# Prompt cross-attention context product moved from plain fp32 to a three-term fp32r split, with new operand buffers and hand-offs

A Trainium2 kernel in raw Bass, reviewed for correctness before it was run.

## The reference

~~~python
import math
import jax
import jax.numpy as jnp
from jax import lax
import numpy as np
D_MODEL = 2048
BATCH = 1
SEQ = 512
DEPTH = 1
DEC_BATCH = 8
DEC_SEQ = 4
PAST_LEN = 4096
PAGE_SIZE = 128
MIX_A = D_MODEL // 2
MIX_B = D_MODEL - MIX_A
GDN_HEADS = 8
GDN_DK = MIX_A // GDN_HEADS
GDN_DV = MIX_A // GDN_HEADS
QK_W = GDN_HEADS * GDN_DK
QKV_W = 2 * QK_W + GDN_HEADS * GDN_DV
CONV_W = 4
CHUNK = 64
POOL_WINDOWS = (2, 4, 8, 16)
POOL_GROUPS = len(POOL_WINDOWS)
POOL_CH = MIX_B // POOL_GROUPS
POOL_BUF = max(POOL_WINDOWS) - 1
N_MEM = 256
X_HEADS = 4
X_HEAD_DIM = D_MODEL // X_HEADS
EPS = 1e-6
COL_ZA = QKV_W
COL_A = COL_ZA + GDN_HEADS * GDN_DV
COL_B = COL_A + GDN_HEADS
COL_U = COL_B + GDN_HEADS
COL_ZB = COL_U + MIX_B
IN_COLS = COL_ZB + MIX_B
kernel_name = "hymba_gdn_pool_memxattn_step"
def rmsnorm(x, g):
    xf = x.astype(jnp.float32)
    y = xf * lax.rsqrt(jnp.mean(xf * xf, axis=-1, keepdims=True) + EPS) * g.astype(jnp.float32)
    return y.astype(x.dtype)
def l2norm(x):
    xf = x.astype(jnp.float32)
    return xf * lax.rsqrt(jnp.sum(xf * xf, axis=-1, keepdims=True) + EPS)
def short_conv(x, buf, w):
    t_len = x.shape[1]
    ext = jnp.concatenate([buf.astype(x.dtype), x], axis=1)
    y = sum(ext[:, j:j + t_len] * w[j] for j in range(CONV_W))
    return jax.nn.silu(y), ext[:, ext.shape[1] - (CONV_W - 1):]
def gated_delta_rule(q, k, v, g, beta, s0, chunk):
    bsz, t_len, n_h, _ = q.shape
    dv = v.shape[-1]
    n_c = t_len // chunk
    def blocks(a):
        a = a.astype(jnp.float32).reshape((bsz, n_c, chunk, n_h) + a.shape[3:])
        return jnp.moveaxis(a, (1, 3), (0, 2))
    qc, kc, vc, bc = blocks(q), blocks(k), blocks(v), blocks(beta)
    gc = jnp.cumsum(blocks(g), axis=-1)
    kb = kc * bc[..., None]
    vb = vc * bc[..., None]
    idx = jnp.arange(chunk)
    incl = idx[:, None] >= idx[None, :]
    strict = idx[:, None] > idx[None, :]
    diff = gc[..., :, None] - gc[..., None, :]
    decay_incl = jnp.exp(jnp.where(incl, diff, -jnp.inf))
    decay_strict = jnp.where(strict, decay_incl, 0.0)
    low = jnp.einsum('nbhik,nbhjk->nbhij', kb, kc) * decay_strict
    eye = jnp.eye(chunk, dtype=jnp.float32)
    t_inv = lax.linalg.triangular_solve(low + eye, jnp.broadcast_to(eye, low.shape),
                                        left_side=True, lower=True, unit_diagonal=True)
    u = jnp.einsum('nbhij,nbhjv->nbhiv', t_inv, vb)
    w = jnp.einsum('nbhij,nbhjk->nbhik', t_inv, kb * jnp.exp(gc)[..., None])
    a_intra = jnp.einsum('nbhik,nbhjk->nbhij', qc, kc) * decay_incl
    def step(s, xs):
        q_, k_, u_, w_, g_, a_ = xs
        v_new = u_ - jnp.einsum('bhck,bhkv->bhcv', w_, s)
        o = (jnp.einsum('bhck,bhkv->bhcv', q_ * jnp.exp(g_)[..., None], s)
             + jnp.einsum('bhij,bhjv->bhiv', a_, v_new))
        g_last = g_[..., -1]
        k_dec = k_ * jnp.exp(g_last[..., None] - g_)[..., None]
        s = s * jnp.exp(g_last)[..., None, None] + jnp.einsum('bhck,bhcv->bhkv', k_dec, v_new)
        return s, o
    s_fin, o = lax.scan(step, s0.astype(jnp.float32), (qc, kc, u, w, gc, a_intra))
    o = jnp.moveaxis(o, (0, 2), (1, 3)).reshape(bsz, t_len, n_h, dv)
    return o, s_fin
def multiscale_pool(u, buf, pos0, pool_w, pool_scale):
    bsz, t_len, c = u.shape
    ext = jnp.concatenate([buf.astype(u.dtype), u], axis=1)
    cs = jnp.cumsum(ext.astype(jnp.float32), axis=1)
    cs = jnp.concatenate([jnp.zeros((bsz, 1, c), jnp.float32), cs], axis=1)
    pos = pos0 + jnp.arange(t_len)
    outs = []
    for gi, win in enumerate(POOL_WINDOWS):
        sl = slice(gi * POOL_CH, (gi + 1) * POOL_CH)
        hi = cs[:, POOL_BUF + 1:POOL_BUF + 1 + t_len, sl]
        lo = cs[:, POOL_BUF + 1 - win:POOL_BUF + 1 - win + t_len, sl]
        cnt = jnp.minimum(win, pos + 1).astype(jnp.float32)[None, :, None]
        d = (hi - lo) / cnt - u[:, :, sl].astype(jnp.float32)
        outs.append(jnp.einsum('btc,cd->btd', d.astype(u.dtype), pool_w[gi]))
    y = jnp.concatenate(outs, axis=-1) * pool_scale
    return y, ext[:, ext.shape[1] - POOL_BUF:]
def memory_kv(mem, norm_mem, w_ck, w_cv):
    bsz, n_mem, _ = mem.shape
    hm = rmsnorm(mem, norm_mem)
    mk = (hm @ w_ck).reshape(bsz, n_mem, X_HEADS, X_HEAD_DIM)
    mv = (hm @ w_cv).reshape(bsz, n_mem, X_HEADS, X_HEAD_DIM)
    return mk, mv
def hybrid_layer(x, mem_k, mem_v, s0, conv_buf, pool_buf, pos0, chunk,
                 norm_mix, w_in, conv_w, a_log, dt_bias, gdn_norm, pool_w, pool_scale, w_out,
                 norm_cross, w_cq, w_co):
    bsz, t_len, _ = x.shape
    h = rmsnorm(x, norm_mix)
    proj = h @ w_in
    qkv, conv_new = short_conv(proj[..., :QKV_W], conv_buf, conv_w)
    q = l2norm(qkv[..., :QK_W].reshape(bsz, t_len, GDN_HEADS, GDN_DK)) * (GDN_DK ** -0.5)
    k = l2norm(qkv[..., QK_W:2 * QK_W].reshape(bsz, t_len, GDN_HEADS, GDN_DK))
    v = qkv[..., 2 * QK_W:].reshape(bsz, t_len, GDN_HEADS, GDN_DV)
    z_a = proj[..., COL_ZA:COL_A].reshape(bsz, t_len, GDN_HEADS, GDN_DV)
    beta = jax.nn.sigmoid(proj[..., COL_B:COL_U].astype(jnp.float32))
    g = -jnp.exp(a_log.astype(jnp.float32)) * jax.nn.softplus(
        proj[..., COL_A:COL_B].astype(jnp.float32) + dt_bias.astype(jnp.float32))
    o, s_new = gated_delta_rule(q, k, v, g, beta, s0, chunk)
    o_a = (rmsnorm(o.astype(x.dtype), gdn_norm) * jax.nn.silu(z_a)).reshape(bsz, t_len, MIX_A)
    pooled, pool_new = multiscale_pool(proj[..., COL_U:COL_ZB], pool_buf, pos0, pool_w, pool_scale)
    o_b = pooled * jax.nn.silu(proj[..., COL_ZB:])
    x = x + jnp.concatenate([o_a, o_b], axis=-1) @ w_out
    h2 = rmsnorm(x, norm_cross)
    qx = (h2 @ w_cq).reshape(bsz, t_len, X_HEADS, X_HEAD_DIM)
    scores = jnp.einsum('bthd,bmhd->bhtm', qx, mem_k).astype(jnp.float32) * (X_HEAD_DIM ** -0.5)
    probs = jax.nn.softmax(scores, axis=-1).astype(x.dtype)
    ctx = jnp.einsum('bhtm,bmhd->bthd', probs, mem_v).reshape(bsz, t_len, D_MODEL)
    x = x + ctx @ w_co
    return x, s_new, conv_new, pool_new
def setup_inputs(seed: int = 0) -> dict:
    key = jax.random.key(seed)
    ks = jax.random.split(key, 26)
    f32 = jnp.float32
    n_l = DEPTH
    def nrm(k, shape, scale):
        return jax.random.normal(k, shape, f32) * scale
    def gain(k, shape):
        return 1.0 + 0.02 * jax.random.normal(k, shape, f32)
    dt = jnp.exp(jax.random.uniform(ks[11], (n_l, GDN_HEADS), f32, math.log(1e-3), math.log(1e-1)))
    dt_bias = dt + jnp.log(-jnp.expm1(-dt))
    a_log = jnp.log(jax.random.uniform(ks[12], (n_l, GDN_HEADS), f32, 1.0, 16.0))
    return {
        "x_prompt": nrm(ks[0], (BATCH, SEQ, D_MODEL), 1.0),
        "x_sample": nrm(ks[1], (DEC_BATCH, DEC_SEQ, D_MODEL), 1.0),
        "mem_prompt": nrm(ks[2], (BATCH, N_MEM, D_MODEL), 1.0),
        "cache_mem_k": nrm(ks[3], (n_l, DEC_BATCH, N_MEM, X_HEADS, X_HEAD_DIM), 1.0),
        "cache_mem_v": nrm(ks[4], (n_l, DEC_BATCH, N_MEM, X_HEADS, X_HEAD_DIM), 1.0),
        "state_delta": nrm(ks[5], (n_l, DEC_BATCH, GDN_HEADS, GDN_DK, GDN_DV), 0.1),
        "state_conv": nrm(ks[6], (n_l, DEC_BATCH, CONV_W - 1, QKV_W), 1.0),
        "state_pool": nrm(ks[7], (n_l, DEC_BATCH, POOL_BUF, MIX_B), 1.0),
        "norm_mix": gain(ks[8], (n_l, D_MODEL)),
        "w_in": nrm(ks[9], (n_l, D_MODEL, IN_COLS), D_MODEL ** -0.5),
        "conv_w": nrm(ks[10], (n_l, CONV_W, QKV_W), CONV_W ** -0.5),
        "a_log": a_log,
        "dt_bias": dt_bias,
        "gdn_norm": gain(ks[13], (n_l, GDN_DV)),
        "pool_w": nrm(ks[14], (n_l, POOL_GROUPS, POOL_CH, POOL_CH), POOL_CH ** -0.5),
        "pool_scale": gain(ks[15], (n_l, MIX_B)),
        "w_out": nrm(ks[16], (n_l, D_MODEL, D_MODEL), D_MODEL ** -0.5),
        "norm_mem": gain(ks[17], (n_l, D_MODEL)),
        "norm_cross": gain(ks[18], (n_l, D_MODEL)),
        "w_cq": nrm(ks[19], (n_l, D_MODEL, D_MODEL), D_MODEL ** -0.5),
        "w_ck": nrm(ks[20], (n_l, D_MODEL, D_MODEL), D_MODEL ** -0.5),
        "w_cv": nrm(ks[21], (n_l, D_MODEL, D_MODEL), D_MODEL ** -0.5),
        "w_co": nrm(ks[22], (n_l, D_MODEL, D_MODEL), D_MODEL ** -0.5),
        "norm_final": gain(ks[23], (D_MODEL,)),
    }
def reference(x_prompt, x_sample, mem_prompt, cache_mem_k, cache_mem_v, state_delta, state_conv,
              state_pool, norm_mix, w_in, conv_w, a_log, dt_bias, gdn_norm, pool_w, pool_scale,
              w_out, norm_mem, norm_cross, w_cq, w_ck, w_cv, w_co, norm_final):
    xp, xs = x_prompt, x_sample
    bp, tp, _ = xp.shape
    ts = xs.shape[1]
    chunk_p = min(CHUNK, tp)
    mk_l, mv_l, dp_l, cp_l, pp_l, ds_l, cs_l, ps_l = [], [], [], [], [], [], [], []
    for l in range(DEPTH):
        lw = dict(norm_mix=norm_mix[l], w_in=w_in[l], conv_w=conv_w[l], a_log=a_log[l],
                  dt_bias=dt_bias[l], gdn_norm=gdn_norm[l], pool_w=pool_w[l],
                  pool_scale=pool_scale[l], w_out=w_out[l], norm_cross=norm_cross[l],
                  w_cq=w_cq[l], w_co=w_co[l])
        mk_p, mv_p = memory_kv(mem_prompt, norm_mem[l], w_ck[l], w_cv[l])
        xp, d_p, c_p, p_p = hybrid_layer(
            xp, mk_p, mv_p,
            jnp.zeros((bp, GDN_HEADS, GDN_DK, GDN_DV), jnp.float32),
            jnp.zeros((bp, CONV_W - 1, QKV_W), xp.dtype),
            jnp.zeros((bp, POOL_BUF, MIX_B), xp.dtype),
            0, chunk_p, **lw)
        xs, d_s, c_s, p_s = hybrid_layer(
            xs, cache_mem_k[l], cache_mem_v[l], state_delta[l], state_conv[l], state_pool[l],
            PAST_LEN, ts, **lw)
        mk_l.append(mk_p); mv_l.append(mv_p); dp_l.append(d_p); cp_l.append(c_p); pp_l.append(p_p)
        ds_l.append(d_s); cs_l.append(c_s); ps_l.append(p_s)
    y_prompt = rmsnorm(xp, norm_final)
    y_sample = rmsnorm(xs, norm_final)
    return (y_prompt, y_sample, jnp.stack(mk_l), jnp.stack(mv_l), jnp.stack(dp_l), jnp.stack(cp_l),
            jnp.stack(pp_l), jnp.stack(ds_l), jnp.stack(cs_l), jnp.stack(ps_l))
_drawn_inputs = setup_inputs
def setup_inputs(seed=0):
    import zlib
    import numpy as np
    out = dict(_drawn_inputs(seed))
    spreads = {}
    factors = {'gdn_norm': 7.543,
     'pool_scale': 8.0,
     'norm_mem': 2.824,
     'norm_cross': 8.0,
     'norm_final': 2.868}
    for name, (base, spread) in spreads.items():
        noise = np.random.default_rng([zlib.crc32(name.encode()), seed]).standard_normal(out[name].shape)
        drawn = base * np.exp(spread * noise) if base else spread * noise
        out[name] = jnp.asarray(drawn.astype(out[name].dtype))
    for name, factor in factors.items():
        out[name] = (out[name] * factor).astype(out[name].dtype)
    return out
~~~

## The kernel before

This version passed the check below.

Parts that the change does not touch are left out, as marked.

~~~python
from contextlib import ExitStack
import numpy as np
import concourse.bass as bass
from concourse import mybir
F32 = mybir.dt.float32
F32R = mybir.dt.float32r
ALU = mybir.AluOpType
ACT = mybir.ActivationFunctionType
AX_X = mybir.AxisListType.X
P = 128
D = 2048
KT = D // P
SEQ = 512
NB, NT = 8, 4
NS = NB * NT
TOK = SEQ + NS
HALF = TOK // 2
HEADS = 8
MEM = 256
XH, XD = 4, 512
DT = XD // P
MIX = 1024
QKV = 3 * MIX
NQKV = QKV // P
COL_A = 4 * MIX
COL_U = COL_A + 2 * HEADS
COL_ZB = COL_U + MIX
WINDOWS = (2, 4, 8, 16)
NG = 4
BUF = 15
EPS = 1e-6
CH = SEQ // P
LEVELS = 7
# ... lines 34 to 37 left out
OWN_BANK = strip_size(0) + strip_size(2)
CSEG = 3 + NT
EXTN = 3 + SEQ + NB * CSEG
YN = EXTN - 3
USEG = BUF + NT
UN = BUF + SEQ + NB * USEG
NTILE = 128
KW = 4
C_ID, C_EPS, C_LNQ, C_ONE, C_INCL, C_OWN, C_UP = 0, 128, 129, 136, 264, 392, 424
NFIRST = C_ONE
T32 = 32
C_SUB = C_UP + T32
C_BLK, C_E16 = C_SUB + P, C_SUB + 2 * P
C_SINCL = C_E16 + BLK
C_SSUB, C_BM = C_SINCL + 32, C_SINCL + 64
C_INV = C_BM + NB
NCONST = C_INV + NG * 16
C_REQ = NCONST
NCONST_ALL = C_REQ + NB * NS
G_MIX, G_MEM, G_CROSS, G_FINAL, G_GDN, G_POOL = 0, 16, 32, 48, 64, 65
NGAIN = 73
NCONV = 4 * NQKV
# ... lines 60 to 89 left out
def build(nc, t):
    with ExitStack() as ctx:
        ARENA, ARENA_END = 16512, 229344
        def sem(name):
            return ctx.enter_context(nc.semaphore(name))
# ... lines 95 to 106 left out
        M_RAW = 0
        M_HIGH = M_RAW + 4 * D
        M_A = M_HIGH + 2 * D
        M_B = M_A + 2 * KT * TOK
        M_C = M_B + KT * TOK
        M_END = (ARENA_END - ARENA) // 32 * 8
# ... lines 113 to 117 left out
        M_LAST = M_END - 64 - 2 * D
# ... lines 119 to 128 left out
        M_W = keep.pos[0]
        M_HIMIX = M_END - KT * TOK
        M_DELTA = M_W + 3400
        M_ROWS = M_END - 576
# ... lines 133 to 135 left out
        pj = ctx.enter_context(nc.psum_tensor("pj", [P, 4, 512], F32))
        dk = ctx.enter_context(nc.psum_tensor("dk", [P, 4, 512], F32))
        xT_d = nc.dram_tensor("xT_scratch", [KT, P, TOK], F32, kind="Internal").ap()
        x2T_d = nc.dram_tensor("x2T_scratch", [KT, P, TOK], F32, kind="Internal").ap()
        kT_d = nc.dram_tensor("kT_scratch", [KT, P, MEM], F32, kind="Internal").ap()
        row_d = nc.dram_tensor("row_scratch", [2, HEADS, TOK], F32, kind="Internal").ap()
# ... lines 142 to 152 left out
        STAGES = ("mem", "head", "pool", "out", "cq", "co")
        FIRST = {"mem": 0, "head": 8, "pool": 16, "out": 20, "cq": 24, "co": 28}
        COUNT = {"mem": 8, "head": 8, "pool": 4, "out": 4, "cq": 4, "co": 4}
# ... lines 156 to 195 left out
        def split_low(dve, stage, j, q):
# ... lines 197 to 201 left out
            lo, w = (low_wide, raw_wide) if is_mem(n) else (low, raw)
            dve.tensor_tensor(lo[q][:], w[q][:], high_of(n, q)[:].bitcast(F32), ALU.subtract).then_inc(lo_split, 1)
        def multiply(pe, stage, j, q, xh, xl, n_tok=TOK, steps=None):
            w = 4 * (FIRST[stage] + j) + q
# ... lines 206 to 250 left out
        MEM_GROUPS, KEY_GROUPS = 8, 4
# ... lines 252 to 527 left out
        SQ = put("sq", [2, TOK], F32, fold_at)
# ... lines 529 to 546 left out
        S_ = slice(0, NS)
        def per_chunk(x):
            return x.unsqueeze(1).to_broadcast([P, CH, P])
        (row_ready, row_stored, row_loaded, s0_loaded, hw_ready, hc_ready, ext_state, ext_turned, st_ready, st_stored,
         conv_step, conv_done) = (sem(n) for n in (
            "row_ready", "row_stored", "row_loaded", "s0_loaded", "hw_ready", "hc_ready", "ext_state", "ext_turned",
            "st_ready", "st_stored", "conv_step", "conv_done"))
        (qk_silu, vz_silu, sq_done, ssq_done, ln_done, rn_done, d_ready, d_exp, eg_ready, kq_normed, qg_ready,
         dmi_ready, db_ready, kk_done, at_ready, lt_ready, u_ready, kd_ready, v_turned, vb_ready) = (
            sem(n) for n in (
                "qk_silu", "vz_silu", "sq_done", "ssq_done", "ln_done", "rn_done", "d_ready", "d_exp", "eg_ready",
                "kq_normed", "qg_ready", "dmi_ready", "db_ready", "kk_done", "at_ready", "lt_ready",
                "u_ready", "kd_ready", "v_turned", "vb_ready"))
        tt_done, t_next = sem("tt_done"), sem("t_next")
# ... lines 561 to 565 left out
        NLEV = LEVELS - L0
        NSUB = 2 * (BLK - 1) + 1
# ... lines 568 to 583 left out
        ab_lo = take("ab_lo", [KT, 64], F32R)
        take = area(M_B, M_B + 10 * TOK)
        r_x, r_e, r_w, r_l, r_g, r_h = (take(f"r_{n}", [TOK]) for n in "xewlgh")
        r_beta, r_egl, r_nb = (take(f"r_{n}", [TOK]) for n in ("beta", "egl", "nb"))
# ... lines 588 to 591 left out
        H_ = slice(0, HEADS)
# ... lines 593 to 613 left out
        def pe_rows(pe):
            pe.wait_ge(ab_low, 1)
            pe.wait_ge(vec_ready, 2)
            for k in range(KT):
                for m, (wt, x) in enumerate(((ab_hi, a_hi), (ab_hi, a_lo), (ab_lo, a_hi))):
                    for b in range(2):
                        mm = pe.matmul(dk[0:64, b, 0:HALF], wt[:, k, :], x[:, k, b * HALF:(b + 1) * HALF],
# ... lines 621 to 645 left out
        ACT_ROWS_BEFORE = {0: 0, 1: 2, 2: 7}
        def dve_rows(dve, q):
# ... lines 648 to 651 left out
            if q == 0:
                dve.wait_ge(ab_high, 1)
                dve.tensor_tensor(ab_lo[:], ab_f[:], ab_hi[:].bitcast(F32), ALU.subtract).then_inc(ab_low, 1)
            if q == 1:
                x, e, w, l, g, u = (r[H_, :] for r in (r_x, r_e, r_w, r_l, r_g, r_h))
# ... lines 657 to 667 left out
            if q == "sums":
# ... lines 669 to 683 left out
                a, b = (r[H_, 0:SEQ].rearrange("p (c n) -> p c n", c=CH) for r in (r_g, r_egl))
                dve.tensor_tensor(b, a[:, :, P - 1:P].to_broadcast([HEADS, CH, P]), a, ALU.subtract)
                a, b = (r[H_, SEQ:TOK].rearrange("p (c n) -> p c n", c=NB) for r in (r_g, r_egl))
                step(dve.tensor_tensor(b, a[:, :, NT - 1:NT].to_broadcast([HEADS, NB, NT]), a, ALU.subtract))
                assert rd[0] == ROWD_GC
            if q == 2:
                dve.wait_ge(rowa, 9)
                dve.scalar_tensor_tensor(r_nb[H_, :], r_nb[H_, :], -1.0, r_beta[H_, :], ALU.mult, ALU.mult).then_inc(row_ready, 1)
            if q == 3:
                dve.wait_ge(col_turned, 1)
                dve.tensor_copy(cols[:, :, 0:4, :], dk[:, 2, 0:128].rearrange("p (q b h) -> p q b h", q=4, b=4))
                dve.tensor_copy(cols[S_, :, 4, :], dk[S_, 2, 128:160].rearrange("p (q h) -> p q h", q=4)).then_inc(cols_ready, 1)
        rd = [0]
        ROWD_GC = 18
        def pe_cols(pe):
            pe.wait_ge(row_ready, 1)
            for i, r in enumerate((r_g, r_beta, r_egl, r_nb)):
                for b in range(4):
                    pe.transpose(dk[:, 2, i * 32 + b * 8:i * 32 + b * 8 + 8], r[H_, b * P:(b + 1) * P], ident[H_, H_])
# ... lines 703 to 749 left out
        def dve_conv(dve, h, q):
            if q == 0:
                at_least(dve, conv_done, 3 * h)
                dve.tensor_copy(hw[:], convw[:, :, :, bass.ds(h, 1)].rearrange("p j g o -> p j (g o)")).then_inc(hw_ready, 1)
                dve.wait_ge(hw_ready, h + 1)
            dve.wait_ge(pj_read, 4 * (8 + h) + q + 1)
            at_least(dve, qk_silu if q < 2 else vz_silu, h)
# ... lines 757 to 762 left out
        def act_delta(act, n, q, cast, rows, late_take=lambda: None):
# ... lines 764 to 795 left out
            if q == 1:
# ... lines 797 to 800 left out
                for r in range(4):
                    at = slice(r * T32, (r + 1) * T32)
                    a = act.activation(lt4[at, :, BLK:T32], lt[at, :, r * T32 + BLK:(r + 1) * T32], ACT.Copy,
                                       scale=cst[at, C_UP + BLK:C_UP + BLK + 1])
                a.then_inc(ltm_ready, 1)
                rows()
            if q == 2:
# ... lines 808 to 814 left out
                for r in range(4):
                    at = slice(r * T32, (r + 1) * T32)
                    act.activation(uu[at, :, at], u32[at, :, :], ACT.Copy)
                for r in range(2):
                    at = slice(r * T32, (r + 1) * T32)
                    act.activation(t64[at, :, at], t32[at, :, :], ACT.Copy)
                act.wait_ge(tt_done, n + 1)
# ... lines 822 to 842 left out
        CONV_C = 3
# ... lines 844 to 855 left out
        def dve_delta(dve, n, q, split, conv):
            if q == 0:
# ... lines 858 to 860 left out
                dve.wait_ge(cols_ready, 1)
                dve.tensor_copy(hc[:, :, 0:4], cols[:, :, 0:4, bass.ds(n, 1)].rearrange("p q b o -> p q (b o)"))
                dve.tensor_copy(hc[S_, :, 4:5], cols[S_, :, 4, bass.ds(n, 1)]).then_inc(hc_ready, 1)
                dve.wait_ge(rn_done, n + 1)
                dve.tensor_tensor(kq[:, 0:2].rearrange("p r n -> p (r n)"), kq[:, 0:2].rearrange("p r n -> p (r n)"), rn,
# ... lines 866 to 868 left out
                for c in range(CH):
                    dve.tensor_scalar(d_[:, c, :], gcb[:, c * P:(c + 1) * P], hc[:, 0, c:c + 1], 0.0, ALU.subtract, ALU.min)
                dve.tensor_scalar(ds_[S_, :], gcb[S_, SEQ:TOK], hc[S_, 0, 4:5], 0.0, ALU.subtract, ALU.min).then_inc(d_ready, 1)
                dve.wait_ge(eg_ready, n + 1)
                dve.wait_ge(kq_normed, n + 1)
                dve.tensor_tensor(kq[:, 2], kq[:, 1], gcb[:], ALU.mult).then_inc(qg_ready, 1)
            if q == 1:
                kk = dk[:, 0:2, :].rearrange("p b (c n) -> p (b c) n", n=2 * P)
                dve.wait_ge(kk_done, n + 1)
                dve.wait_ge(db_ready, n + 1)
                dve.tensor_tensor(lt[:], kk[:, :, 0:P], db_, ALU.mult)
                dve.tensor_tensor(lts[S_, :], dk[S_, 2, 0:NS], dbs[S_, :], ALU.mult).then_inc(lt_ready, 1)
# ... lines 881 to 962 left out
        def sample_r(dve, n):
# ... lines 964 to 967 left out
            dve.wait_ge(rt_step, 2 * n + 1)
            dve.tensor_tensor(tmp, vs[:, SEQ:TOK], tmp, ALU.subtract).then_inc(rt_step, 1)
            dve.wait_ge(rt_step, 2 * n + 2)
            dve.tensor_tensor(rt, tmp, betab[:, SEQ:TOK], ALU.mult).then_inc(rt_ready, 1)
        def pool_delta(pool, n, q, old, last=lambda: None):
            if q != 2:
                last()
            if q == 0:
# ... lines 976 to 978 left out
                pool.tensor_tensor(db_, d_, betab[:, 0:SEQ].rearrange("p (c n) -> p c n", c=CH), ALU.mult)
                pool.tensor_tensor(dbs[S_, :], ds_[S_, :], betab[S_, SEQ:TOK], ALU.mult).then_inc(db_ready, 1)
                pool.wait_ge(db_ready, n + 1)
                pool.tensor_tensor(d_, d_, per_chunk(incl), ALU.mult)
                pool.tensor_tensor(ds_[S_, :], ds_[S_, :], cst[S_, C_SINCL:C_SINCL + NS], ALU.mult).then_inc(dmi_ready, 1)
# ... lines 984 to 998 left out
        def pe_delta(n):
# ... lines 1000 to 1063 left out
            def level32_u(pe):
# ... lines 1065 to 1070 left out
                mm.then_inc(tu_done, 1)
            top, bottom = slice(0, 2 * T32), slice(2 * T32, 4 * T32)
            def level64_p_wait(pe):
                pe.wait_ge(t_ready, n + 1)
# ... lines 1075 to 1145 left out
        PLACE = [
# ... lines 1147 to 1151 left out
        EXT_AT = {1: 8, 2: 12, 3: 4}
# ... lines 1153 to 1157 left out
        def sp_delta(sp, n, q):
            if q == 0:
                at_least(sp, s_ready, 4 * n)
                at_least(sp, s0_scaled, n)
                at_least(sp, rt_ready, n)
                for i, o in enumerate((gcb, betab)):
                    sp.dma_start(o[:], row_d[i, bass.ds(n, 1), :].to_broadcast([P, TOK])).then_inc(row_loaded, 16)
                at_least(sp, s0_stored, 16 * n)
# ... lines 1166 to 1284 left out
        mix_hi = put("mix_hi", [KT, TOK], F32R, M_HIMIX)
        mix_lo = put("mix_lo", [KT, TOK], F32R, M_B)
        (spool_loaded, spool_turned, ux_zero, ucol_ready, ux_turned, ust_ready, ust_stored, win_step, d_tile, pw_loaded,
         pooled, ob_done, mix_high, mix_low, old_rows) = (sem(n) for n in (
# ... lines 1289 to 1318 left out
        def sp_ust(sp, g, i):
            sp.wait_ge(ust_ready, 2 * g + i + 1)
            c = slice(g * 256 + i * P, g * 256 + i * P + P)
            sp.dma_start(t["pool_prompt"][0, 0, :, c], ust[0:BUF, 0, :]).then_inc(ust_stored, 16)
            for b in range(NB):
# ... lines 1324 to 1370 left out
        MIX_PARTS = ((0, 4), (4, 8), (8, 14), (14, 16))
# ... lines 1372 to 1380 left out
        def mix_take_low(dve, m):
            a, b = MIX_PARTS[m]
            dve.wait_ge(mix_high, m + 1)
            dve.tensor_tensor(mix_lo[:, a:b, :], mixo[:, a:b, :], mix_hi[:, a:b, :].bitcast(F32), ALU.subtract).then_inc(mix_low, 1)
        def dve_windows(dve, g, i):
            n = 2 * g + i
# ... lines 1387 to 1401 left out
            dve.wait_ge(win_step, wn[0])
            dve.tensor_tensor(dpool[:, i, 0:16], other[:, 0:16], ux[:, BUF:BUF + 16], ALU.subtract)
            dve.scalar_tensor_tensor(dpool[:, i, 16:SEQ], src[:, BUF + 16:BUF + SEQ], iw, ux[:, BUF + 16:BUF + SEQ], ALU.mult, ALU.subtract)
            dve.scalar_tensor_tensor(sample3(dpool[:, i]), u_sample(src)[:, :, BUF:USEG], iw, u_sample(ux[:])[:, :, BUF:USEG],
                                     ALU.mult, ALU.subtract).then_inc(d_tile, 1)
        wn = [0]
        def dve_map(dve, g):
# ... lines 1409 to 1542 left out
        def dve_out(dve):
            def body(j):
                for q in range(4):
# ... lines 1546 to 1559 left out
                    dve.scalar_tensor_tensor(a_lo[:, bass.ds(i, 1), :].rearrange("p o n -> p (o n)"), x2[q % 2][:],
                                             gain[:, bass.ds(G_CROSS + i, 1)],
                                             a_hi[:, bass.ds(i, 1), :].rearrange("p o n -> p (o n)").bitcast(F32),
                                             ALU.mult, ALU.subtract).then_inc(h_low, 1)
            body(0)
            with dve.Fori(1, 4) as j:
                body(j)
        TOKEN_PARTS = (slice(0, 2 * P), slice(2 * P, TOK))
# ... lines 1568 to 1591 left out
        def pe_out(pe):
# ... lines 1593 to 1603 left out
            with pe.Fori(1, 4) as j:
                for q in range(4):
                    multiply(pe, "out", j, q, tokens(mix_hi), tokens(mix_lo))
        qx = put("qx", [KT, TOK], F32, M_B)
        col2 = put("col2", [16], F32, M_END - 64)
        rsb = put("rsb", [NS], F32, M_END - 48)
# ... lines 1610 to 1665 left out
        def dve_cq(dve):
            def body(j):
                for q in range(4):
                    if not (is_final(j) and q == 3):
                        split_low(dve, "cq", j, q + 1)
                    if is_first(j) and q == 1:
# ... lines 1672 to 1674 left out
                        dve.wait_ge(col2_inv, 1)
                        dve.tensor_scalar(col2[:, 0:4], col2[:, 0:4], XD ** -0.5, None, ALU.mult)
                        dve.tensor_scalar(rsb[:], rsb[:], XD ** -0.5, None, ALU.mult).then_inc(col2_ready, 1)
                        dve.wait_ge(own_loaded.sem, own_loaded.at(16))
                        dve.wait_ge(col2_ready, 1)
# ... lines 1680 to 1687 left out
            dve.wait_ge(pj_read, 112)
            dve.wait_ge(qs_scaled, 1)
        def token_sums(pe):
            pe.wait_ge(acc_done, 16)
            for i in range(4):
                pe.matmul(dk[:, 0, i:i + 1], acc[:, i * P:(i + 1) * P], ones[:, 0:1], start=True, stop=True)
            pe.matmul(dk[:, 1, 0:NS], ones, acc[:, SEQ:TOK], start=True, stop=True).then_inc(sums_done, 1)
        def pe_cq(pe):
            pe.wait_ge(h_low, 15)
            multiply(pe, "cq", 0, 0, tokens(a_hi), tokens(a_lo), TOK,
                     {14: [lambda pe: pe.wait_ge(h_low, 16)], 15: [lambda pe: token_sums(pe)]})
            for q in range(1, 4):
                multiply(pe, "cq", 0, q, tokens(a_hi), tokens(a_lo))
            with pe.Fori(1, 4) as j:
                for q in range(4):
                    multiply(pe, "cq", j, q, tokens(a_hi), tokens(a_lo))
        take = area(M_W, M_END - 64 - 2 * NB * NS)
        prb = take("prb", [4, MEM])
        ptb = take("ptb", [2, SEQ])
        prt = take("prt", [2, XH, NS])
        prs = take("prs", [MEM])
        m8 = take("m8", [16])
        M_MASKED = take.pos[0]
        qmb = [take(f"qmb{i}", [KT, NS]) for i in range(2)]
        pmb = [put(f"pmb{i}", [2, XH, NS], F32, M_MASKED + i * 2 * XH * NS) for i in range(4)]
        svr = take("svr", [XD])
        assert take.pos[0] >= M_W + 6 * TOK
        ktb = [take(f"ktb{i}", [DT, MEM]) for i in range(2)]
        vtb = [take(f"vtb{i}", [2, XD]) for i in range(2)]
        kct = [[put(f"kct{i}_{h}", [DT, MEM], F32, M_A + i * KT * TOK + h * DT * MEM) for h in range(XH)] for i in range(2)]
        SLOTS = ("w", "raw_a", "raw_b", "high", "hi_end", "lo_end")
        kv = {"w": take("kv_w", [2, D]), "raw_a": put("kv_raw_a", [2, D], F32, M_RAW),
              "raw_b": put("kv_raw_b", [2, D], F32, M_RAW + 2 * D), "high": put("kv_high", [2, D], F32, M_HIGH),
              "hi_end": put("kv_hi_end", [2, D], F32, M_A + 8 * TOK),
              "lo_end": put("kv_lo_end", [2, D], F32, M_A + KT * TOK + 8 * TOK)}
        kv_loaded = {name: sem(f"kv_{name}_loaded") for name in SLOTS}
        KEYS_AT = (("w", 1), ("raw_a", 1), ("raw_b", 1), ("high", 1), ("hi_end", 1), ("lo_end", 1), ("w", 2), ("raw_b", 2))
        VALUES_AT = (("raw_a", 2), ("high", 2), ("hi_end", 2), ("lo_end", 2), ("w", 3), ("raw_b", 3), ("high", 3), ("w", 4))
        def load_half(sp, cache_of, b, m, places):
            slot, _ = places[b]
            sp.dma_start(kv[slot][:, m, :], cache_of[0, b, m * P:(m + 1) * P, :, :].rearrange("p h d -> p (h d)")).then_inc(
                kv_loaded[slot], 16)
        def loaded(pe, b, places):
            slot, use = places[b]
            pe.wait_ge(kv_loaded[slot], 32 * use)
        m4 = put("m4", [16], F32, M_END - 16)
        ktb_loaded = [sem(f"ktb_loaded{i}") for i in range(2)]
        vtb_loaded = [sem(f"vtb_loaded{i}") for i in range(2)]
        kc_turned = Reused(t0_done, HEADS)
        sk_done = Reused(p1_done, 3 * HEADS)
        svr_turned = Reused(kk_done, HEADS)
        prs_turned = Reused(v_turned, HEADS)
        sv_done = Reused(tu_done, 3 * HEADS)
        sc_done = Reused(ks_done, 3 * HEADS)
        p_turned = Reused(vn_done, 4 * HEADS)
        cx_done = Reused(so_done, 4 * HEADS)
        kct_a = Reused(p1_ready, 3 * HEADS)
        svr_a = Reused(sq_done, 2 * HEADS)
        qm_ready = Reused(lt_ready, HEADS)
        pm_ready = Reused(masked, HEADS)
        exp_s = Reused(ln_done, HEADS)
        prt_ready = Reused(rn_done, HEADS)
        sv_high = Reused(d_exp, HEADS)
        exp_p = Reused(eg_ready, HEADS)
        ptb_a = Reused(oln_done, HEADS)
        cx_high = Reused(rno_ready, HEADS)
        kct_v = Reused(u_next, 3 * HEADS)
        nmax_s = Reused(d_ready, HEADS)
        prs_ready = Reused(kq_normed, HEADS)
        ctx_low_s = Reused(qg_ready, HEADS)
        mx_done = Reused(at_ready, HEADS)
        nmax = Reused(u_ready, HEADS)
        prb_ready = Reused(kd_ready, HEADS)
        ptb_v = Reused(vb_ready, HEADS)
        cx_low = Reused(r_ready, 3 * HEADS)
        rcp_p = Reused(vn_ready, 4 * HEADS)
        rcp_s = Reused(hc_ready, HEADS)
        mm_s = Reused(comp_ready, HEADS)
        def sp_attention(sp):
            keys, values = t["cache_mem_k"], t["cache_mem_v"]
            def load(cache_of, b, places):
                for m in range(2):
                    load_half(sp, cache_of, b, m, places)
            sp.wait_ge(tile_done, 112)
            load_half(sp, keys, 2, 1, KEYS_AT)
            for b in (3, 4, 5):
                load(keys, b, KEYS_AT)
            sp.wait_ge(kc_turned.sem, kc_turned.at(4))
            load(keys, 6, KEYS_AT)
            sp.wait_ge(kc_turned.sem, kc_turned.at(12))
            load(keys, 7, KEYS_AT)
            for b, turned in ((0, 2), (1, 4), (2, 5), (3, 6), (4, 7), (5, 8)):
                sp.wait_ge(kc_turned.sem, kc_turned.at(4 * turned))
                load(values, b, VALUES_AT)
            for h in range(2, XH):
                sp.wait_ge(sc_done.sem, sc_done.at(h - 1))
                sp_ktb(sp, h)
            sp.wait_ge(cx_done.sem, cx_done.at(4))
            sp_vtb(sp, 2)
            sp.wait_ge(sv_done.sem, sv_done.at(2))
            load(values, 6, VALUES_AT)
            for q in range(2):
                sp.dma_start(raw[q][:], source("co", 0, q)).then_inc(w_loaded[q], 16)
            sp.wait_ge(cx_done.sem, cx_done.at(8))
            sp_vtb(sp, 3)
            sp.wait_ge(sv_done.sem, sv_done.at(5))
# ... lines 1794 to 1796 left out
        def sp_ktb(sp, h):
            sp.dma_start(ktb[h % 2][:], kT_d[DT * h:DT * h + DT].rearrange("k p m -> p k m")).then_inc(ktb_loaded[h % 2], 16)
        def sp_vtb(sp, h):
            sp.dma_start(vtb[h % 2][:], t["mem_v_prompt"][0, 0, :, h, :].rearrange("(m p) d -> p m d", p=P)).then_inc(vtb_loaded[h % 2], 16)
        def turned_at(u):
            return (dk[:, 0:2, :], dk[:, 2:4, :], pj[:, 2:4, :])[u % 3]
        def pe_sample_keys(pe):
            def turn(b, h):
                u = 4 * b + h
                at_least(pe, kct_a, u - 2)
                at_least(pe, kct_v, u - 2)
                for d in range(DT):
                    for m in range(2):
                        o = (d % 2) * 256 + m * P
                        mm = pe.transpose(turned_at(u)[:, d // 2, o:o + P],
                                          kv[KEYS_AT[b][0]][:, m, h * XD + d * P:h * XD + (d + 1) * P], ident)
                mm.then_inc(kc_turned.sem, 1)
            def scores(b):
                pe.wait_ge(qm_ready.sem, qm_ready.at(b + 1))
                pe.wait_ge(kct_a.sem, kct_a.at(4 * b + 4))
                pe.wait_ge(kct_v.sem, kct_v.at(4 * b + 4))
                for d in range(DT):
                    for h in range(XH):
                        mm = pe.matmul(pj[h * NS:(h + 1) * NS, 0, 0:MEM], qmb[b % 2][:, DT * h + d, :], kct[b % 2][h][:, d, :],
                                       start=(b == 0 and d == 0), stop=(b == NB - 1 and d == DT - 1))
                mm.then_inc(sk_done.sem, 1)
            pe.wait_ge(pj_read, 112)
# ... lines 1824 to 1838 left out
        def probabilities(dve, b):
            at_least(dve, sv_done, b - 3)
            dve.tensor_tensor(pmb[b % 4][:].rearrange("p m h n -> p (m h) n"), prt[:].rearrange("p m h n -> p (m h) n"),
                              own[:, b:b + 1, :].to_broadcast([P, 2 * XH, NS]), ALU.mult).then_inc(pm_ready.sem, 1)
        def take_keys(eng, b, mine):
            at_least(eng, sk_done, b - 1)
            for h in range(XH):
                u = 4 * b + h
                eng.wait_ge(kc_turned.sem, kc_turned.at(u + 1))
                o, i = kct[b % 2][h][:, 2 * mine:2 * mine + 2, :].rearrange("p d m -> p (d m)"), turned_at(u)[:, mine, :]
                if mine:
                    eng.tensor_copy(o, i).then_inc(kct_v.sem, 1)
                else:
                    eng.activation(o, i, ACT.Copy).then_inc(kct_a.sem, 1)
        def scp(h):
            return dk[:, 2 * (h % 2):2 * (h % 2) + 2, :]
        def pe_attention(pe):
            pe_sample_keys(pe)
            def scores(h):
                pe.wait_ge(ktb_loaded[h % 2], 16 * (h // 2) + 16)
                if h == 0:
                    pe.wait_ge(kct_a.sem, kct_a.at(32))
                    pe.wait_ge(kct_v.sem, kct_v.at(32))
                if h > 1:
                    pe.wait_ge(ptb_a.sem, ptb_a.at(h - 1))
                    pe.wait_ge(ptb_v.sem, ptb_v.at(h - 1))
                for i in range(4):
                    for d in range(DT):
                        mm = pe.matmul(scp(h)[:, i // 2, (i % 2) * 256:(i % 2) * 256 + 256], qx[:, DT * h + d, i * P:(i + 1) * P],
                                       ktb[h % 2][:, d, :], start=(d == 0), stop=(d == DT - 1))
                mm.then_inc(sc_done.sem, 1)
            def turn(h):
                pe.wait_ge(prb_ready.sem, prb_ready.at(h + 1))
                for m in range(2):
                    for i in range(4):
                        mm = pe.transpose(scp(h)[:, m, i * P:(i + 1) * P], prb[:, i, m * P:(m + 1) * P], ident)
                mm.then_inc(p_turned.sem, 1)
            def context(h, ds):
                if 0 in ds:
                    pe.wait_ge(ptb_a.sem, ptb_a.at(h + 1))
                    pe.wait_ge(ptb_v.sem, ptb_v.at(h + 1))
                    pe.wait_ge(vtb_loaded[h % 2], 16 * (h // 2) + 16)
                for d in ds:
                    at_least(pe, cx_low, 4 * h + d - 1)
                    for m in range(2):
                        mm = pe.matmul(pj[:, 2 + d % 2, :], vtb[h % 2][:, m, d * P:(d + 1) * P], ptb[:, m, :], start=(m == 0), stop=(m == 1))
                    mm.then_inc(cx_done.sem, 1)
            def values(b):
                pe.wait_ge(pm_ready.sem, pm_ready.at(b + 1))
                loaded(pe, b, VALUES_AT)
                for m in range(2):
                    for h in range(XH):
                        mm = pe.matmul(pj[h * NS:(h + 1) * NS, 0, :], pmb[b % 4][:, m, h, :],
                                       kv[VALUES_AT[b][0]][:, m, h * XD:(h + 1) * XD],
                                       start=(b == 0 and m == 0), stop=(b == NB - 1 and m == 1))
                mm.then_inc(sv_done.sem, 1)
            every = range(DT)
            scores(0)
            scores(1)
            pe.wait_ge(prs_ready.sem, prs_ready.at(1))
            for m in range(2):
                mm = pe.transpose(pj[:, 1, m * P:(m + 1) * P], prs[:, m * P:(m + 1) * P], ident)
            mm.then_inc(prs_turned.sem, 1)
            turn(0)
# ... lines 1903 to 1919 left out
            pe.wait_ge(svr_a.sem, svr_a.at(1))
            for d in range(DT):
                mm = pe.transpose(pj[:, 1, d * P:(d + 1) * P], svr[:, d * P:(d + 1) * P], ident)
            mm.then_inc(svr_turned.sem, 1)
            context(3, every[2:4])
        def by_head(x):
            return x[:, :, SEQ:TOK].rearrange("p (h d) n -> p d h n", h=XH)
        svt = pj[:, 1, :].rearrange("p (d h n) -> p d h n", d=DT, h=XH)
        def act_attention(act):
            act.wait_ge(tile_done, 112)
            for b in range(NB):
                take_keys(act, b, 0)
            act.wait_ge(nmax_s.sem, nmax_s.at(1))
            act.activation(prs[:], pj[:, 0, 0:MEM], ACT.Exp, bias=m8[:, 1:2], accum_out=m8[:, 2:3]).then_inc(exp_s.sem, 1)
            def exps(h):
                act.wait_ge(nmax.sem, nmax.at(h + 1))
                at_least(act, p_turned, h)
                for i in range(4):
                    a = act.activation(prb[:, i, :], scp(h)[:, i // 2, (i % 2) * 256:(i % 2) * 256 + 256], ACT.Exp,
                                       scale=col2[:, i:i + 1], bias=m4[:, 4 + i:5 + i], accum_out=m4[:, 8 + i:9 + i])
                a.then_inc(exp_p.sem, 1)
            exps(0)
            act.wait_ge(prs_turned.sem, prs_turned.at(1))
            act.activation(prt[:].rearrange("p m h n -> p (m h n)"), pj[:, 1, 0:MEM], ACT.Copy).then_inc(prt_ready.sem, 1)
            for h in range(XH):
                act.wait_ge(p_turned.sem, p_turned.at(h + 1))
                at_least(act, cx_done, 4 * h)
                act.activation(ptb[:, 0, :], scp(h)[:, 0, :], ACT.Copy).then_inc(ptb_a.sem, 1)
                if h + 1 < XH:
                    exps(h + 1)
                else:
                    act.wait_ge(sv_done.sem, sv_done.at(8))
                    act.activation(svr[:], pj[:, 0, :], ACT.Copy).then_inc(svr_a.sem, 1)
                    cast_high(act, "co", 0, 0)
                for d in range(DT):
                    if h + 1 == XH and d == 2:
                        act.wait_ge(svr_turned.sem, svr_turned.at(1))
                        act.activation(by_head(a_hi), svt, ACT.Copy).then_inc(sv_high.sem, 1)
                    act.wait_ge(cx_done.sem, cx_done.at(4 * h + d + 1))
                    act.activation(a_hi[:, DT * h + d, 0:SEQ], pj[:, 2 + d % 2, :], ACT.Copy).then_inc(cx_high.sem, 1)
        def dve_attention(dve):
            dve.wait_ge(tile_done, 112)
            for b in range(NB):
                queries(dve, b)
                take_keys(dve, b, 1)
            dve.wait_ge(sk_done.sem, sk_done.at(NB))
            dve.tensor_reduce(m8[:, 0:1], pj[:, 0, 0:MEM], AX_X, ALU.max).then_inc(mm_s.sem, 1)
            dve.wait_ge(mm_s.sem, mm_s.at(1))
            dve.tensor_scalar(m8[:, 1:2], m8[:, 0:1], -1.0, None, ALU.mult).then_inc(nmax_s.sem, 1)
            def maxima(h):
                dve.wait_ge(sc_done.sem, sc_done.at(h + 1))
                dve.tensor_reduce(m4[:, 12:16], scp(h).rearrange("p b (i m) -> p (b i) m", i=2), AX_X, ALU.max).then_inc(mx_done.sem, 1)
                dve.wait_ge(mx_done.sem, mx_done.at(h + 1))
                at_least(dve, exp_p, h)
                dve.scalar_tensor_tensor(m4[:, 4:8], m4[:, 12:16], -1.0, col2[:, 0:4], ALU.mult, ALU.mult).then_inc(nmax.sem, 1)
            def over_sums(h):
                dve.wait_ge(exp_p.sem, exp_p.at(h + 1))
                dve.reciprocal(m4[:, 0:4], m4[:, 8:12]).then_inc(rcp_p.sem, 1)
                dve.wait_ge(rcp_p.sem, rcp_p.at(h + 1))
                dve.tensor_tensor(prb[:], prb[:], m4[:, 0:4].unsqueeze(2).to_broadcast([P, 4, MEM]), ALU.mult).then_inc(prb_ready.sem, 1)
            maxima(0)
            dve.wait_ge(exp_s.sem, exp_s.at(1))
            dve.reciprocal(m8[:, 3:4], m8[:, 2:3]).then_inc(rcp_s.sem, 1)
            dve.wait_ge(rcp_s.sem, rcp_s.at(1))
            dve.tensor_scalar(prs[:], prs[:], m8[:, 3:4], None, ALU.mult).then_inc(prs_ready.sem, 1)
            over_sums(0)
            for h in range(XH):
                if h + 1 < XH:
                    maxima(h + 1)
                if h == 0:
                    dve.wait_ge(prt_ready.sem, prt_ready.at(1))
                    for b in range(4):
                        probabilities(dve, b)
                dve.wait_ge(p_turned.sem, p_turned.at(h + 1))
                at_least(dve, cx_done, 4 * h)
                dve.tensor_copy(ptb[:, 1, :], scp(h)[:, 1, :]).then_inc(ptb_v.sem, 1)
                if h in (1, 2):
                    for b in (2 * h + 2, 2 * h + 3):
                        probabilities(dve, b)
                if h + 1 == XH:
                    split_low(dve, "co", 0, 0)
                for d in range(DT):
                    if d == 2 and h + 1 < XH:
                        over_sums(h + 1)
                    if h + 1 == XH and d == 2:
                        dve.wait_ge(sv_high.sem, sv_high.at(1))
                        dve.tensor_tensor(by_head(a_lo), svt, by_head(a_hi).bitcast(F32), ALU.subtract).then_inc(ctx_low_s.sem, 1)
                    dve.wait_ge(cx_high.sem, cx_high.at(4 * h + d + 1))
                    dve.tensor_tensor(a_lo[:, DT * h + d, 0:SEQ], pj[:, 2 + d % 2, :], a_hi[:, DT * h + d, 0:SEQ].bitcast(F32),
                                      ALU.subtract).then_inc(cx_low.sem, 1)
        xg = put("xg", [KT, TOK], F32, M_B)
        take = area(M_W + 6 * TOK + 64, M_LAST)
        yb = [take(f"yb{i}", [D]) for i in range(2)]
        rs3 = take("rs3", [8])
# ... lines 2014 to 2151 left out
        def pe_co(pe):
            def multiply_half(u, steps):
# ... lines 2154 to 2160 left out
                for k in range(KT):
                    for m, (wt, x) in enumerate(((high_last[q], a_hi), (high_last[q], a_lo), (low[q], a_hi))):
                        mm = pe.matmul(half_product(u), wt[:, k, :], x[:, k, part], start=(k == 0 and m == 0), stop=(k == KT - 1 and m == 2))
                    if k == KT - 1:
# ... lines 2165 to 2249 left out
INPUTS = ("x_prompt", "x_sample", "mem_prompt", "cache_mem_k", "cache_mem_v", "state_delta", "state_conv", "state_pool",
          "norm_mix", "w_in", "conv_w", "a_log", "dt_bias", "gdn_norm", "pool_w", "pool_scale", "w_out", "norm_mem",
          "norm_cross", "w_cq", "w_ck", "w_cv", "w_co", "norm_final")
OUTPUTS = (("y_prompt", (1, SEQ, D)), ("y_sample", (NB, NT, D)),
           ("mem_k_prompt", (1, 1, MEM, XH, XD)), ("mem_v_prompt", (1, 1, MEM, XH, XD)),
           ("delta_prompt", (1, 1, HEADS, P, P)), ("conv_prompt", (1, 1, 3, QKV)), ("pool_prompt", (1, 1, BUF, MIX)),
           ("delta_sample", (1, NB, HEADS, P, P)), ("conv_sample", (1, NB, 3, QKV)), ("pool_sample", (1, NB, BUF, MIX)))
def kernel(**inputs):
# ... lines 2258 to 2264 left out
    for name in INPUTS + ("consts",):
        a = arrays[f"in_{name}_dram"]
        t[name] = nc.dram_tensor(f"in_{name}_dram", a.shape, mybir.dt.from_np(a.dtype), kind="ExternalInput").ap()
    for i, (name, shape) in enumerate(OUTPUTS):
        t[name] = nc.dram_tensor(f"out_{i}_dram", shape, F32, kind="ExternalOutput").ap()
# ... lines 2270 to 2273 left out
~~~

## The change

The prompt's probability × value product stops running as plain fp32 matmuls. Probabilities and values are each split into an fp32r high part (a ScalarE copy) and an fp32r low part (a VectorE subtraction), and each context tile accumulates hi·hi, lo·hi and hi·lo in PSUM. The extra buffers take no new SBUF: `vt_lo` is written in place over `vtb`, while `vt_hi` and `pt_lo` lie over parts of `qx`, the queries. Two spare semaphores, `vt_high` and `vt_low`, carry the value split, and the `ptb_a`/`ptb_v` counts double because each head now splits two halves.

~~~diff
--- before.py
+++ after.py
@@ -1702,9 +1702,12 @@
                 for q in range(4):
                     multiply(pe, "cq", j, q, tokens(a_hi), tokens(a_lo))
         take = area(M_W, M_END - 64 - 2 * NB * NS)
         prb = take("prb", [4, MEM])
-        ptb = take("ptb", [2, SEQ])
+        pt_hi = take("pt_hi", [2, SEQ], F32R)
+        pt_lo = put("pt_lo", [2, SEQ], F32R, M_B + 2 * DT * TOK)
+        vt_hi = [put(f"vt_hi{i}", [2, XD], F32R, M_B + i * 2 * XD) for i in range(2)]
+        assert 4 * XD <= DT * TOK and 2 * SEQ <= DT * TOK
         prt = take("prt", [2, XH, NS])
         prs = take("prs", [MEM])
         m8 = take("m8", [16])
         M_MASKED = take.pos[0]
@@ -1712,8 +1715,9 @@
         pmb = [put(f"pmb{i}", [2, XH, NS], F32, M_MASKED + i * 2 * XH * NS) for i in range(4)]
         svr = take("svr", [XD])
         assert take.pos[0] >= M_W + 6 * TOK
         ktb = [take(f"ktb{i}", [DT, MEM]) for i in range(2)]
+        vt_lo = [put(f"vt_lo{i}", [2, XD], F32R, take.pos[0] + i * 2 * XD) for i in range(2)]
         vtb = [take(f"vtb{i}", [2, XD]) for i in range(2)]
         kct = [[put(f"kct{i}_{h}", [DT, MEM], F32, M_A + i * KT * TOK + h * DT * MEM) for h in range(XH)] for i in range(2)]
         SLOTS = ("w", "raw_a", "raw_b", "high", "hi_end", "lo_end")
         kv = {"w": take("kv_w", [2, D]), "raw_a": put("kv_raw_a", [2, D], F32, M_RAW),
@@ -1761,8 +1765,10 @@
         ptb_v = Reused(vb_ready, HEADS)
         cx_low = Reused(r_ready, 3 * HEADS)
         rcp_p = Reused(vn_ready, 4 * HEADS)
         rcp_s = Reused(hc_ready, HEADS)
+        vt_high = Reused(db_ready, HEADS)
+        vt_low = Reused(hw_ready, HEADS)
         mm_s = Reused(comp_ready, HEADS)
         def sp_attention(sp):
             keys, values = t["cache_mem_k"], t["cache_mem_v"]
             def load(cache_of, b, places):
@@ -1859,10 +1865,10 @@
                 if h == 0:
                     pe.wait_ge(kct_a.sem, kct_a.at(32))
                     pe.wait_ge(kct_v.sem, kct_v.at(32))
                 if h > 1:
-                    pe.wait_ge(ptb_a.sem, ptb_a.at(h - 1))
-                    pe.wait_ge(ptb_v.sem, ptb_v.at(h - 1))
+                    pe.wait_ge(ptb_a.sem, ptb_a.at(2 * h - 2))
+                    pe.wait_ge(ptb_v.sem, ptb_v.at(2 * h - 2))
                 for i in range(4):
                     for d in range(DT):
                         mm = pe.matmul(scp(h)[:, i // 2, (i % 2) * 256:(i % 2) * 256 + 256], qx[:, DT * h + d, i * P:(i + 1) * P],
                                        ktb[h % 2][:, d, :], start=(d == 0), stop=(d == DT - 1))
@@ -1874,15 +1880,18 @@
                         mm = pe.transpose(scp(h)[:, m, i * P:(i + 1) * P], prb[:, i, m * P:(m + 1) * P], ident)
                 mm.then_inc(p_turned.sem, 1)
             def context(h, ds):
                 if 0 in ds:
-                    pe.wait_ge(ptb_a.sem, ptb_a.at(h + 1))
-                    pe.wait_ge(ptb_v.sem, ptb_v.at(h + 1))
-                    pe.wait_ge(vtb_loaded[h % 2], 16 * (h // 2) + 16)
+                    pe.wait_ge(ptb_a.sem, ptb_a.at(2 * h + 2))
+                    pe.wait_ge(vt_low.sem, vt_low.at(h + 1))
+                    pe.wait_ge(ptb_v.sem, ptb_v.at(2 * h + 2))
                 for d in ds:
                     at_least(pe, cx_low, 4 * h + d - 1)
+                    cols = slice(d * P, (d + 1) * P)
                     for m in range(2):
-                        mm = pe.matmul(pj[:, 2 + d % 2, :], vtb[h % 2][:, m, d * P:(d + 1) * P], ptb[:, m, :], start=(m == 0), stop=(m == 1))
+                        for u, (v, p) in enumerate(((vt_hi, pt_hi), (vt_lo, pt_hi), (vt_hi, pt_lo))):
+                            mm = pe.matmul(pj[:, 2 + d % 2, :], v[h % 2][:, m, cols], p[:, m, :],
+                                           start=(m == 0 and u == 0), stop=(m == 1 and u == 2))
                     mm.then_inc(cx_done.sem, 1)
             def values(b):
                 pe.wait_ge(pm_ready.sem, pm_ready.at(b + 1))
                 loaded(pe, b, VALUES_AT)
@@ -1937,17 +1946,25 @@
                 for i in range(4):
                     a = act.activation(prb[:, i, :], scp(h)[:, i // 2, (i % 2) * 256:(i % 2) * 256 + 256], ACT.Exp,
                                        scale=col2[:, i:i + 1], bias=m4[:, 4 + i:5 + i], accum_out=m4[:, 8 + i:9 + i])
                 a.then_inc(exp_p.sem, 1)
+            def values_high(h):
+                act.wait_ge(vtb_loaded[h % 2], 16 * (h // 2) + 16)
+                act.wait_ge(sc_done.sem, sc_done.at(2))
+                at_least(act, cx_done, 4 * (h - 1))
+                act.activation(vt_hi[h % 2][:], vtb[h % 2][:], ACT.Copy).then_inc(vt_high.sem, 1)
             exps(0)
+            values_high(0)
             act.wait_ge(prs_turned.sem, prs_turned.at(1))
             act.activation(prt[:].rearrange("p m h n -> p (m h n)"), pj[:, 1, 0:MEM], ACT.Copy).then_inc(prt_ready.sem, 1)
             for h in range(XH):
                 act.wait_ge(p_turned.sem, p_turned.at(h + 1))
                 at_least(act, cx_done, 4 * h)
-                act.activation(ptb[:, 0, :], scp(h)[:, 0, :], ACT.Copy).then_inc(ptb_a.sem, 1)
+                for m in range(2):
+                    act.activation(pt_hi[:, m, :], scp(h)[:, m, :], ACT.Copy).then_inc(ptb_a.sem, 1)
                 if h + 1 < XH:
                     exps(h + 1)
+                    values_high(h + 1)
                 else:
                     act.wait_ge(sv_done.sem, sv_done.at(8))
                     act.activation(svr[:], pj[:, 0, :], ACT.Copy).then_inc(svr_a.sem, 1)
                     cast_high(act, "co", 0, 0)
@@ -1976,14 +1993,18 @@
                 dve.wait_ge(exp_p.sem, exp_p.at(h + 1))
                 dve.reciprocal(m4[:, 0:4], m4[:, 8:12]).then_inc(rcp_p.sem, 1)
                 dve.wait_ge(rcp_p.sem, rcp_p.at(h + 1))
                 dve.tensor_tensor(prb[:], prb[:], m4[:, 0:4].unsqueeze(2).to_broadcast([P, 4, MEM]), ALU.mult).then_inc(prb_ready.sem, 1)
+            def values_low(h):
+                dve.wait_ge(vt_high.sem, vt_high.at(h + 1))
+                dve.tensor_tensor(vt_lo[h % 2][:], vtb[h % 2][:], vt_hi[h % 2][:].bitcast(F32), ALU.subtract).then_inc(vt_low.sem, 1)
             maxima(0)
             dve.wait_ge(exp_s.sem, exp_s.at(1))
             dve.reciprocal(m8[:, 3:4], m8[:, 2:3]).then_inc(rcp_s.sem, 1)
             dve.wait_ge(rcp_s.sem, rcp_s.at(1))
             dve.tensor_scalar(prs[:], prs[:], m8[:, 3:4], None, ALU.mult).then_inc(prs_ready.sem, 1)
             over_sums(0)
+            values_low(0)
             for h in range(XH):
                 if h + 1 < XH:
                     maxima(h + 1)
                 if h == 0:
@@ -1991,9 +2012,13 @@
                     for b in range(4):
                         probabilities(dve, b)
                 dve.wait_ge(p_turned.sem, p_turned.at(h + 1))
                 at_least(dve, cx_done, 4 * h)
-                dve.tensor_copy(ptb[:, 1, :], scp(h)[:, 1, :]).then_inc(ptb_v.sem, 1)
+                for m in range(2):
+                    dve.wait_ge(ptb_a.sem, ptb_a.at(2 * h + m + 1))
+                    dve.tensor_tensor(pt_lo[:, m, :], scp(h)[:, m, :], pt_hi[:, m, :].bitcast(F32), ALU.subtract).then_inc(ptb_v.sem, 1)
+                if h + 1 < XH:
+                    values_low(h + 1)
                 if h in (1, 2):
                     for b in (2 * h + 2, 2 * h + 3):
                         probabilities(dve, b)
                 if h + 1 == XH:
~~~

## The check

The check is the build for the chip, then a run in the instruction-level simulator with its race detector on. The run must end, and the outputs must be finite and agree with the reference within bounds. The ways it can end:

A. it passes
B. a data race: two accesses to the same memory (SBUF, PSUM or DRAM) that nothing orders, a PSUM bank conflict among them
C. a semaphore race: a wait that different increments can meet, or an increment or clear that is not ordered with a wait and can change what the wait sees
D. deadlock or hang: instructions wait on each other for ever, whether the build finds the cycle, the simulator stops, or the run times out
E. NaN or inf turns up in an output or on the way
F. wrong values: finite, but they differ from the reference by more than the check allows
G. a read of memory that was never written or still holds another tile's data, or an access out of bounds
H. the build refuses the kernel: no space, an operand or instruction that the hardware rules do not allow, or a check of the builder such as low-precision accumulation
I. the chip stops the program with an error

## The review, before the run

The riskiest part is the overlays on `qx`, so they come first.

**`qx` layout.** `qx` is `[KT, TOK]` at `M_B`, and head h owns tiles 4h to 4h+3. With TOK = 544 a head spans 2176 words. Head 0 is 0–2175, head 1 is 2176–4351 and head 2 is 4352–6527.

**`vt_hi` over head 0.**
- It occupies words 0–2047, inside head 0.
- `values_high` waits `sc_done.at(2)`, so `scores(0)` has finished reading.
- The sample columns are read by `queries` on DVE. That precedes `maxima(0)`, then `nmax`, then `exps(0)`, then `values_high(0)`. Safe.

**`pt_lo` at `M_B + 2 * DT * TOK`.**
- This is word 4352, for 1024 words, so it covers 4352–5375. That is all of `qx` tile 8 and columns 0–479 of tile 9, both belonging to head 2.
- DVE first writes it at h = 0, after `p_turned.at(1)`.
- `scores(2)` reads `qx[:, DT * h + d, ...]`, tiles 8–11, and first waits `ptb_v.at(2 * h - 2)` = at(2). Only the two `pt_lo` writes of head 0 can raise that count.
- So `scores(2)` always runs after head 0's low probabilities have replaced its queries. No placement of `scores(2)` in the hidden PE lines avoids this.
- The assert checks only that the buffer fits in one head, not that the head is finished. Head 1 (`DT * TOK`) would be finished, because `turn(0)` follows `scores(1)`.

**Is it a race?** No.
- Head 0's write precedes the read through `ptb_v`.
- The next write, at h = 1, follows `maxima(2)` on the same engine, which waits `sc_done.at(3)`.
- The detector has nothing unordered to report, and the bytes are written and finite.

**Size of the error.**
- Prompt tokens 0–479 lose 256 of 512 contraction terms in head 2; tokens 480–511 lose 128. Tiny fp32r residuals replace them.
- With `norm_cross` ×8 and `norm_mem` ×2.824, scaled scores have a spread near 22, so the softmax is almost one-hot and often picks another memory row.
- A quarter of the context is then wrong, and `w_co` spreads it over all of `y_prompt`. This is far above rounding.

**`vt_lo` over `vtb`.** The addresses are identical, since the put uses `take.pos[0]` before the two takes. The elementwise in-place subtract is sound. `sp_vtb(2)` and `sp_vtb(3)` wait `cx_done` 4 and 8, after PE has read the old low values. Safe.

**`vt_hi` reuse.** `at_least(act, cx_done, 4 * (h - 1))` gives 4 for head 2 and 8 for head 3, the last reads of the same slot. Safe.

**PSUM banks.** The Trainium skill's page "PSUM — Partial Sum Buffer" says two engines must not touch one bank and quadrant together. DVE reads half m only after `ptb_a.at(2 * h + m + 1)`, so ACT on half 1 and DVE on half 0 use different banks. `scores(h)` waits for both halves from both engines. Safe.

**Counts.** `ptb_a` and `ptb_v` rise by two per head. Context waits 2h+2, and scores waits 2h−2, which is everything through head h−2. `db_ready` and `hw_ready` each end the delta stage at 8, matching the `HEADS` base; `vt_high` and `vt_low` add one per head.

**Deadlock.**
- `values_high(3)` needs `sp_vtb(3)`, which needs `sv_done.at(2)` and `cx_done.at(8)`.
- `probabilities(5)` already forces `sv_done` 2 before DVE drains head 1, and ACT has passed `cx_done` 8 before it reaches `values_high(3)`.
- `values_low(h+1)` waits on ACT work that, of DVE's trip h, needs only `maxima(h+1)`, already issued. No cycle.

**Accumulation and dtypes.** There are six matmuls per bank, with start on the first and stop on the last. Operands are fp32r pairs, as in the other stages. Dropping lo·lo is harmless. Local `cols` and `u` shadow nothing used inside `context`.

**Open point.** `xg` also lies at `M_B`, and the wait before its first write is hidden. If it waits only for the last scores, it would race with `vt_hi` and `pt_lo`.

Least trust: the `pt_lo` address.

A 3%, B 8%, C 1%, D 2%, E 1%, F 82%, G 1%, H 1%, I 1%

Forecast: F

## The result

The version read memory that it had not written, or went out of bounds.

~~~text
RuntimeError: Attempt to read data for sbuf tensor qx_160 (id: 117) accessed memory that's potentially conflicting with
  - pt_lo_167 (line 96, 
~~~

## The repair

A later version passed the same check. Against the failing version:

~~~diff
--- before.py
+++ after.py
@@ -1698,19 +1698,19 @@
                      {14: [lambda pe: pe.wait_ge(h_low, 16)], 15: [lambda pe: token_sums(pe)]})
             for q in range(1, 4):
                 multiply(pe, "cq", 0, q, tokens(a_hi), tokens(a_lo))
             with pe.Fori(1, 4) as j:
                 for q in range(4):
                     multiply(pe, "cq", j, q, tokens(a_hi), tokens(a_lo))
         take = area(M_W, M_END - 64 - 2 * NB * NS)
         prb = take("prb", [4, MEM])
         pt_hi = take("pt_hi", [2, SEQ], F32R)
-        pt_lo = put("pt_lo", [2, SEQ], F32R, M_B + 2 * DT * TOK)
+        pt_lo = put("pt_lo", [2, SEQ], F32R, M_B + DT * TOK)
         vt_hi = [put(f"vt_hi{i}", [2, XD], F32R, M_B + i * 2 * XD) for i in range(2)]
         assert 4 * XD <= DT * TOK and 2 * SEQ <= DT * TOK
         prt = take("prt", [2, XH, NS])
         prs = take("prs", [MEM])
         m8 = take("m8", [16])
         M_MASKED = take.pos[0]
         qmb = [take(f"qmb{i}", [KT, NS]) for i in range(2)]
         pmb = [put(f"pmb{i}", [2, XH, NS], F32, M_MASKED + i * 2 * XH * NS) for i in range(4)]
         svr = take("svr", [XD])
~~~

## Why

The fault is the address in `pt_lo = put("pt_lo", [2, SEQ], F32R, M_B + 2 * DT * TOK)`. The new buffer lies on queries that are still needed.

**The overlap.** `qx` is `[KT, TOK]` at `M_B`, with `TOK` = 544 words per tile and `DT` = 4 tiles per head.
- `M_B + 2 * DT * TOK` is word 4352 of `qx`, the start of tile 8 and of head 2.
- `pt_lo` holds 2 × 512 = 1024 words, so it covers words 4352 to 5375.
- That is all of tile 8 (4352–4895) and columns 0–479 of tile 9 (4896–5439).

**The order of events.**
- PE issues `scores(0)`, `scores(1)`, then `turn(0)`.
- In trip h = 0, DVE waits `p_turned.at(1)`, then writes both halves of `pt_lo`. Each write increments `ptb_v`.
- `scores(2)` first waits `ptb_v.sem, ptb_v.at(2 * h - 2)`, which is at(2). Only those two writes can have raised the count that far.
- Its first matmul (i = 0, d = 0) then reads `qx[:, DT * h + d, i * P:(i + 1) * P]`: tile 8, columns 0–127. Those bytes now hold `pt_lo`, and no line shown writes them through `qx` again.

The simulator refused this read because the bytes were last written through another tensor. The message, as far as it is printed, names this pair: a read of `qx_160` "accessed memory that's potentially conflicting with" `pt_lo_167`. The semaphores order the write before the read, so there is no race to report. The read is refused before any output can be compared.

**The repair.** One line changes: `pt_lo` moves to `M_B + DT * TOK`.
- It now covers words 2176 to 3199, which is head 1's tile 4 and columns 0–479 of tile 5.
- Head 1's prompt queries are read by `scores(1)`. Before the first write of `pt_lo`, DVE runs `maxima(1)`, which waits `sc_done.at(2)`, so `scores(0)` and `scores(1)` have both finished.
- DVE also issues every `queries(dve, b)` before `maxima(0)` and in between waits `sk_done.at(NB)`, which PE raises only after waiting for `qm_ready`, so any read it makes of the sample columns (its body is left out) has finished.
- `vt_hi` ends at word 2047, below 2176, so the two new buffers do not meet.
- Heads 2 and 3 (words 4352 and up) stay intact until `scores(2)` and `scores(3)` read them.

This cures the fault rather than silencing the check, because head 2's queries are no longer overwritten. The later version passed the same check.

**What had no part in it.** The repair leaves the rest of the change as it was: `vt_hi`, `vt_lo` over `vtb`, `vt_high`, `vt_low`, the doubled `ptb_a`/`ptb_v` counts and the six-matmul accumulation. The assert `2 * SEQ <= DT * TOK` is also unchanged. It bounds the size to one head's span but cannot tell which head that span belongs to.

**What is not settled.** The printed message is cut off and names no reading instruction or head. That the reader is `scores(2)` follows from the code. Its call lies among the left-out lines of `pe_attention`, but its own wait places it after both writes wherever it is called.

## On a chip

It would do harm on a chip: by the code, `scores(2)` would multiply the low parts of head 0's probabilities in place of 256 of the 512 query terms for prompt tokens 0–479 and 128 of them for tokens 480–511, giving wrong prompt outputs. This rests on the code's addresses and waits; nothing shown describes a chip-side check of which tensor owns SBUF bytes, and a chip run is not run.

## The review in hindsight

The review found the cause exactly but chose another letter. Its deciding step was the `qx` layout worked in words, followed by the remark that `scores(2)` "first waits `ptb_v.at(2 * h - 2)` = at(2)", so the overwrite always comes first. It also named head 1 (`DT * TOK`) as the span that would be finished, which is where the repair puts the buffer.

What went wrong was the conclusion drawn from "The detector has nothing unordered to report, and the bytes are written and finite." That sentence holds, but the review took it to mean that an ordered read of finite bytes runs on to the comparison. Here the simulator also refused a read through one tensor of bytes that another tensor had since taken, and G covers memory that still holds another tile's data. The review's own facts met that condition: `qx` is read through its own name, the last writer is `pt_lo`, and no write to `qx` is shown between. G was given 1% and F 82%.

The error estimate concerns what would follow if the read were allowed, which was not run. The doubt about `xg` at `M_B` is answered for the check: the repair keeps `vt_hi` there and `pt_lo` over `qx`, and that version passes.

## What to carry to other kernels

When a new buffer is laid over an older tensor, list the remaining reads of that tensor by index, and compare the last read of the covered range with the first write of the new buffer. An assert on size alone does not show that the covered range is finished with. An overwrite that semaphores put before the old tensor's read is no race, but where nothing writes those bytes through the old tensor in between, this simulator refused that read, so expect that refusal before any comparison of values.
